# Key loads of attention head 1 in free weight slots, later output-projection prefetch, and reordered PE work around mixing and the feed-forward products

A Trainium2 kernel in Tile, reviewed for correctness before it was run.

## The reference

~~~python
import math
import jax, jax.numpy as jnp
from jax import lax
import numpy as np
D_MODEL = 1024
BATCH = 1
SEQ = 256
DEPTH = 2
DEC_BATCH = 1
DEC_SEQ = 1024
PAST_LEN = 256
GRID_W = 64
POOL_WINDOWS = (2, 4, 8, 16)
N_POOL_GROUPS = len(POOL_WINDOWS)
POOL_WIDTH = D_MODEL // 4
POOL_GROUP = POOL_WIDTH // N_POOL_GROUPS
ATTN_WIDTH = D_MODEL // 2
N_HEADS = 4
V_DIM = ATTN_WIDTH // N_HEADS
QK_DIM = V_DIM // 2
Q_BLOCK = 128
ROPE_BASE = 10000.0
ROPE_AXIS_DIM = QK_DIM // 2
CHUNK = 128
SGU_WIDTH = D_MODEL // 4
SGU_GROUPS = 4
SGU_GROUP_DIM = SGU_WIDTH // SGU_GROUPS
QK_WIDTH = N_HEADS * 2 * QK_DIM
IN_WIDTH = POOL_WIDTH + 2 * QK_WIDTH + ATTN_WIDTH + 2 * SGU_WIDTH
MIX_WIDTH = POOL_WIDTH + ATTN_WIDTH + SGU_WIDTH
SPLITS = (POOL_WIDTH, POOL_WIDTH + QK_WIDTH, POOL_WIDTH + 2 * QK_WIDTH,
          POOL_WIDTH + 2 * QK_WIDTH + ATTN_WIDTH)
D_FF = -(-8 * D_MODEL // (3 * 256)) * 256
N_MOD = 6
EPS = 1e-6
kernel_name = "hybrid_pool_diffattn_sgu_prefix_dit_step"
def rms_norm(x, g):
    xf = x.astype(jnp.float32)
    y = xf * lax.rsqrt(jnp.mean(xf * xf, axis=-1, keepdims=True) + EPS)
    return (y * g.astype(jnp.float32)).astype(x.dtype)
def layer_norm(x, g):
    xf = x.astype(jnp.float32)
    mu = jnp.mean(xf, axis=-1, keepdims=True)
    xc = xf - mu
    y = xc * lax.rsqrt(jnp.mean(xc * xc, axis=-1, keepdims=True) + EPS)
    return (y * g.astype(jnp.float32)).astype(x.dtype)
def ada_modulation(cond, w, b):
    m = jax.nn.silu(cond) @ w + b
    return jnp.split(m[:, None, :], N_MOD, axis=-1)
def multiscale_pool(x):
    L = x.shape[1]
    xf = x.astype(jnp.float32)
    cs = jnp.concatenate([jnp.zeros_like(xf[:, :1]), jnp.cumsum(xf, axis=1)], axis=1)
    t = np.arange(L)
    outs = []
    for g, w in enumerate(POOL_WINDOWS):
        lo = np.clip(t - w // 2, 0, L)
        hi = np.clip(t + w - w // 2, 0, L)
        sl = slice(g * POOL_GROUP, (g + 1) * POOL_GROUP)
        seg = cs[..., sl]
        cnt = jnp.asarray((hi - lo).astype(np.float32))[None, :, None]
        outs.append((seg[:, hi] - seg[:, lo]) / cnt - xf[..., sl])
    return jnp.concatenate(outs, axis=-1).astype(x.dtype)
def axial_rope_tables(L):
    n_rows = L // GRID_W
    rows = np.repeat(np.arange(n_rows), GRID_W).astype(np.float32)
    cols = np.tile(np.arange(GRID_W), n_rows).astype(np.float32)
    inv = 1.0 / (ROPE_BASE ** (np.arange(0, ROPE_AXIS_DIM, 2, dtype=np.float32) / ROPE_AXIS_DIM))
    ar, ac = rows[:, None] * inv[None], cols[:, None] * inv[None]
    return (jnp.asarray(np.cos(ar)), jnp.asarray(np.sin(ar)),
            jnp.asarray(np.cos(ac)), jnp.asarray(np.sin(ac)))
def _rotate(x, cos, sin):
    n = x.shape[-1] // 2
    x1, x2 = x[..., :n], x[..., n:]
    c, s = cos[None, :, None, :], sin[None, :, None, :]
    return jnp.concatenate([x1 * c - x2 * s, x2 * c + x1 * s], axis=-1)
def apply_axial_rope(x, cos_r, sin_r, cos_c, sin_c):
    xf = x.astype(jnp.float32)
    xr = _rotate(xf[..., :ROPE_AXIS_DIM], cos_r, sin_r)
    xc = _rotate(xf[..., ROPE_AXIS_DIM:], cos_c, sin_c)
    return jnp.concatenate([xr, xc], axis=-1).astype(x.dtype)
def diff_attention(q1, q2, k1, k2, v, lam):
    B, Lq = q1.shape[:2]
    nb = Lq // Q_BLOCK
    scale = QK_DIM ** -0.5
    def to_blocks(q):
        return q.reshape(B, nb, Q_BLOCK, N_HEADS, QK_DIM).transpose(1, 0, 2, 3, 4)
    def block(args):
        a1, a2 = args
        s1 = jnp.einsum('bqhd,bkhd->bhqk', a1, k1, preferred_element_type=jnp.float32) * scale
        s2 = jnp.einsum('bqhd,bkhd->bhqk', a2, k2, preferred_element_type=jnp.float32) * scale
        p = jax.nn.softmax(s1, axis=-1) - lam * jax.nn.softmax(s2, axis=-1)
        return jnp.einsum('bhqk,bkhe->bqhe', p.astype(v.dtype), v)
    out = lax.map(block, (to_blocks(q1), to_blocks(q2)))
    return out.transpose(1, 0, 2, 3, 4).reshape(B, Lq, N_HEADS, V_DIM)
def chunk_spatial_gating(uv, g_n, w_s, b_s):
    B, L, _ = uv.shape
    u, v = jnp.split(jax.nn.gelu(uv), 2, axis=-1)
    v = layer_norm(v, g_n).reshape(B, L // CHUNK, CHUNK, SGU_GROUPS, SGU_GROUP_DIM)
    v = jnp.einsum('gpq,bnqgc->bnpgc', w_s, v) + b_s.T[None, None, :, :, None]
    return u * v.reshape(B, L, SGU_WIDTH)
def setup_inputs(seed: int = 0) -> dict:
    key = jax.random.key(seed)
    ks = jax.random.split(key, 32)
    f32 = jnp.float32
    nrm = lambda k, shape, s: (jax.random.normal(k, shape, f32) * s)
    gain = lambda k, shape: 1.0 + 0.02 * jax.random.normal(k, shape, f32)
    return {
        "x_prompt": nrm(ks[0], (BATCH, SEQ, D_MODEL), 1.0),
        "x_sample": nrm(ks[1], (DEC_BATCH, DEC_SEQ, D_MODEL), 1.0),
        "cache_k": nrm(ks[2], (DEC_BATCH, DEPTH, PAST_LEN, N_HEADS, 2 * QK_DIM), 1.0),
        "cache_v": nrm(ks[3], (DEC_BATCH, DEPTH, PAST_LEN, N_HEADS, V_DIM), 1.0),
        "c": nrm(ks[4], (DEC_BATCH, D_MODEL), 1.0),
        "c_ctx": nrm(ks[5], (D_MODEL,), 1.0),
        "norm1_g": gain(ks[6], (DEPTH, D_MODEL)),
        "w_ada": nrm(ks[7], (DEPTH, D_MODEL, N_MOD * D_MODEL), 0.5 * D_MODEL ** -0.5),
        "b_ada": nrm(ks[8], (DEPTH, N_MOD * D_MODEL), 0.02),
        "w_in": nrm(ks[9], (DEPTH, D_MODEL, IN_WIDTH), D_MODEL ** -0.5),
        "w_pool": nrm(ks[10], (DEPTH, N_POOL_GROUPS, POOL_GROUP, POOL_GROUP), POOL_GROUP ** -0.5),
        "pool_scale": gain(ks[11], (DEPTH, POOL_WIDTH)),
        "lam_q1": nrm(ks[12], (DEPTH, QK_DIM), 0.1),
        "lam_k1": nrm(ks[13], (DEPTH, QK_DIM), 0.1),
        "lam_q2": nrm(ks[14], (DEPTH, QK_DIM), 0.1),
        "lam_k2": nrm(ks[15], (DEPTH, QK_DIM), 0.1),
        "subln_g": gain(ks[16], (DEPTH, V_DIM)),
        "sgu_norm_g": gain(ks[17], (DEPTH, SGU_WIDTH)),
        "w_sgu": nrm(ks[18], (DEPTH, SGU_GROUPS, CHUNK, CHUNK), CHUNK ** -0.5),
        "b_sgu": nrm(ks[19], (DEPTH, SGU_GROUPS, CHUNK), 0.02),
        "w_out": nrm(ks[20], (DEPTH, MIX_WIDTH, D_MODEL), MIX_WIDTH ** -0.5),
        "norm2_g": gain(ks[21], (DEPTH, D_MODEL)),
        "w_ffn_in": nrm(ks[22], (DEPTH, D_MODEL, 2 * D_FF), D_MODEL ** -0.5),
        "w_ffn_out": nrm(ks[23], (DEPTH, D_FF, D_MODEL), D_FF ** -0.5),
        "final_g": gain(ks[24], (D_MODEL,)),
    }
def reference(x_prompt, x_sample, cache_k, cache_v, c, c_ctx, norm1_g, w_ada, b_ada, w_in,
              w_pool, pool_scale, lam_q1, lam_k1, lam_q2, lam_k2, subln_g, sgu_norm_g,
              w_sgu, b_sgu, w_out, norm2_g, w_ffn_in, w_ffn_out, final_g):
    def layer(x, l, cond, rope, ctx_k, ctx_v):
        B, L, _ = x.shape
        sh1, sc1, g1, sh2, sc2, g2 = ada_modulation(cond, w_ada[l], b_ada[l])
        h = rms_norm(x, norm1_g[l]) * (1.0 + sc1) + sh1
        p_pool, p_q, p_k, p_v, p_uv = jnp.split(h @ w_in[l], SPLITS, axis=-1)
        pooled = multiscale_pool(p_pool).reshape(B, L, N_POOL_GROUPS, POOL_GROUP)
        y_a = jnp.einsum('blgc,gcd->blgd', pooled, w_pool[l]).reshape(B, L, POOL_WIDTH) * pool_scale[l]
        q = p_q.reshape(B, L, N_HEADS, 2, QK_DIM)
        k = p_k.reshape(B, L, N_HEADS, 2, QK_DIM)
        q1, q2, k1, k2 = q[..., 0, :], q[..., 1, :], k[..., 0, :], k[..., 1, :]
        if rope is not None:
            q1, q2, k1, k2 = (apply_axial_rope(t, *rope) for t in (q1, q2, k1, k2))
        k_cat = jnp.concatenate([k1, k2], axis=-1)
        v = p_v.reshape(B, L, N_HEADS, V_DIM)
        if ctx_k is not None:
            k_all = jnp.concatenate([ctx_k, k_cat], axis=1)
            v_all = jnp.concatenate([ctx_v, v], axis=1)
        else:
            k_all, v_all = k_cat, v
        lam_init = 0.8 - 0.6 * math.exp(-0.3 * l)
        lam = (jnp.exp(jnp.sum(lam_q1[l].astype(jnp.float32) * lam_k1[l].astype(jnp.float32)))
               - jnp.exp(jnp.sum(lam_q2[l].astype(jnp.float32) * lam_k2[l].astype(jnp.float32)))
               + lam_init)
        y_b = diff_attention(q1, q2, k_all[..., :QK_DIM], k_all[..., QK_DIM:], v_all, lam)
        y_b = (rms_norm(y_b, subln_g[l]) * (1.0 - lam_init)).reshape(B, L, ATTN_WIDTH)
        y_c = chunk_spatial_gating(p_uv, sgu_norm_g[l], w_sgu[l], b_sgu[l])
        y = jnp.concatenate([y_a, y_b, y_c], axis=-1) @ w_out[l]
        x = x + g1 * y
        h2 = rms_norm(x, norm2_g[l]) * (1.0 + sc2) + sh2
        gate, up = jnp.split(h2 @ w_ffn_in[l], 2, axis=-1)
        x = x + g2 * ((jax.nn.silu(gate) * up) @ w_ffn_out[l])
        return x, k_cat, v
    cond_ctx = c_ctx[None, :]
    xp = x_prompt
    ks_new, vs_new = [], []
    for l in range(DEPTH):
        xp, k_l, v_l = layer(xp, l, cond_ctx, None, None, None)
        ks_new.append(k_l)
        vs_new.append(v_l)
    y_prompt = rms_norm(xp, final_g)
    new_cache_k = jnp.stack(ks_new, axis=1)
    new_cache_v = jnp.stack(vs_new, axis=1)
    rope = axial_rope_tables(x_sample.shape[1])
    xs = x_sample
    for l in range(DEPTH):
        xs, _, _ = layer(xs, l, c, rope, cache_k[:, l], cache_v[:, l])
    y_sample = rms_norm(xs, final_g)
    return (y_prompt, y_sample, new_cache_k, new_cache_v)
_drawn_inputs = setup_inputs
def setup_inputs(seed=0):
    import zlib
    import numpy as np
    out = dict(_drawn_inputs(seed))
    spreads = {}
    factors = {'cache_k': 2.9,
     'norm1_g': 2.885,
     'pool_scale': 8.0,
     'lam_q1': 4.097,
     'lam_k1': 3.2,
     'lam_q2': 3.876,
     'lam_k2': 5.032,
     'subln_g': 8.0,
     'sgu_norm_g': 8.0,
     'b_sgu': 8.0,
     'norm2_g': 6.611,
     'final_g': 2.843}
    for name, (base, spread) in spreads.items():
        noise = np.random.default_rng([zlib.crc32(name.encode()), seed]).standard_normal(out[name].shape)
        drawn = base * np.exp(spread * noise) if base else spread * noise
        out[name] = __import__('jax').numpy.asarray(drawn.astype(out[name].dtype))
    for name, factor in factors.items():
        out[name] = (out[name] * factor).astype(out[name].dtype)
    return out
~~~

## The kernel before

This version passed the check below.

Parts that the change does not touch are left out, as marked.

~~~python
import math
from contextlib import ExitStack
import numpy as np
import concourse.bass as bass
import concourse.bacc as bacc
import concourse.tile as tile
from concourse import mybir
from concourse.bass_utils import run_bass_kernel_spmd
F32 = mybir.dt.float32
F32R = mybir.dt.float32r
AF = mybir.ActivationFunctionType
ALU = mybir.AluOpType
AX = mybir.AxisListType
PSUM = bass.MemoryType.PSUM
DRAM = bass.MemoryType.DRAM
P = 128
D = 1024
KD = D // P
DEPTH = 2
SEQ = 256
DEC = 1024
T = SEQ + DEC
PAST = 256
NH = 4
DFF = 2816
NF = DFF // P
NKEY = PAST + DEC
GRID_W = 64
EPS = 1e-6
CH = ((0, 256), (256, 512), (768, 512))
COND = (0, 1, 1)
WINDOWS = (2, 4, 8, 16)
PADW = 8 + SEQ + 8 + DEC + 8
PADO = (8, 8 + SEQ + 8, 8 + SEQ + 8 + 512)
SWAP = [(i + 16) % 32 for i in range(32)]
FIRST = 7
PRE = (1, 2, 3, 4, 5)
AFTER = (7, 1, 8, 2, 9, 3, 10, 4, 11, 5, 12, 0) + tuple(range(13, NF))
C_N1, C_N2, C_NF = 0, 16, 32
C_ADA, C_PS, C_SUB, C_BS = 40, 136, 140, 142
C_IW, C_RT = 150, 152
NCOL = 152 + 2 * 16
def build(tc, d):
    nc = tc.nc
    V, S, G, PE = nc.vector, nc.scalar, nc.gpsimd, nc.tensor
    top = ExitStack()
    cp = top.enter_context(tc.tile_pool(name="cp", bufs=1))
    sm = top.enter_context(tc.tile_pool(name="sm", bufs=2))
    wp = top.enter_context(tc.tile_pool(name="wp", bufs=1))
    actp = top.enter_context(tc.tile_pool(name="actp", bufs=1))
    psb = top.enter_context(tc.tile_pool(name="psb", bufs=2, space=PSUM))
    dr = top.enter_context(tc.tile_pool(name="dr", bufs=1, space=DRAM))
# ... lines 53 to 57 left out
    def opened(stack, name, **kw):
        return stack.enter_context(tc.tile_pool(name=nm(name), bufs=1, reuse_waits="tile", **kw))
    def psum():
        return psb.tile([P, 512], F32, tag="b", name=nm("ps"))
    condr = cp.tile([P, KD, 2], F32, name="condr")
    nc.sync.dma_start(condr, d["condT"])
    cols = cp.tile([P, NCOL], F32, name="cols")
    nc.scalar.dma_start(cols, d["cols"])
    ident = cp.tile([P, P], F32, name="ident")
    nc.scalar.dma_start(ident, d["ident"])
    misc = cp.tile([P, 6], F32, name="misc")
# ... lines 69 to 73 left out
    mods = [cp.tile([P, 48, 2], F32, name=f"mod{l}") for l in range(DEPTH)]
    A1 = [cp.tile([P, KD, 2], F32, name=f"A1_{l}") for l in range(DEPTH)]
    A2 = [cp.tile([P, KD, 2], F32, name=f"A2_{l}") for l in range(DEPTH)]
    KS = [dr.tile([2, NH, P, SEQ + NKEY], F32R, name=f"KS{l}") for l in range(DEPTH)]
    QS = [dr.tile([2, NH, P, T], F32R, name=f"QS{l}") for l in range(DEPTH)]
    VS = [dr.tile([T, NH * P], F32, name=f"VS{l}") for l in range(DEPTH)]
    MS = [dr.tile([2, 4, P, T], F32R, name=f"MS{l}") for l in range(DEPTH)]
    XS = dr.tile([D, T], F32, name="XS")
    CS = dr.tile([2, D], F32, name="CS")
    FS = [dr.tile([NF, P, T], F32, name=f"FS{l}") for l in range(DEPTH)]
    def ld(dst, src):
        nc.sync.dma_start(dst.bitcast(F32), src.bitcast(F32))
    def raw_slab(src):
        raw = wp.tile([P, 1024], F32, tag="raw", bufs=2, name=nm("raw"))
# ... lines 88 to 94 left out
    def wtile():
        return wp.tile([P, 2, 1024], F32R, tag="w", bufs=4, name=nm("w"))
    def wraw(src, i):
        if i % 3 == 2 and "rx" in pools:
            raw = pools["rx"].tile([P, 1024], F32, tag="rx", name=nm("raw"))
# ... lines 100 to 108 left out
    def sums(l, f, i, first=False, pre=False):
# ... lines 110 to 114 left out
        def half(raw):
            w = pools["wh"].tile([P, 2, 512], F32R, tag="wh", bufs=3, name=nm("wh"))
# ... lines 117 to 142 left out
    def want(l):
# ... lines 144 to 164 left out
        for f in range(NF):
            add(d["w_fo"][l, f * P:(f + 1) * P])
    def fetch(n):
        while queue and len(ready) < n:
            queue.pop(0)()
    def load_w(n, ahead=4):
        fetch(ahead)
        return [ready.pop(0) for _ in range(n)]
# ... lines 173 to 185 left out
    def act_tiles(nme, last=3):
        return [actp.tile([P, 2, KD, n], F32R, tag=f"act{c}", name=nm(nme))
# ... lines 188 to 204 left out
    def ada_cols(b, sel, row):
        pt = psb.tile([P, 4, 2], F32, tag="b", name=nm("adat"))
# ... lines 207 to 213 left out
    def ada_cond(pool):
        condb = pool.tile([P, 2, D], F32, name=nm("condb"))
# ... lines 216 to 230 left out
    def ada_half(l, j, u, pool, first):
        wt = pool.tile([P, 512], F32, tag="ra", bufs=2, name=nm("ra"))
        nc.sync.dma_start(wt, d["w_adaT"][l, j, :, u * 512:(u + 1) * 512])
        junk = psum()
        for q in range(2):
            o = mods[l][:, j, q:q + 1]
            V.tensor_tensor_reduce(
                out=junk, in0=wt, in1=pools["condh"][:, q], scale=1.0,
                scalar=cols[:, C_ADA + l * 48 + j:C_ADA + l * 48 + j + 1] if first else o,
                op0=ALU.mult, op1=ALU.add, accum_out=o)
    def gain(dst, l, col, g0, k0=0, n=KD):
        for q in range(2):
            V.scalar_tensor_tensor(
# ... lines 244 to 246 left out
    class Norm:
# ... lines 248 to 264 left out
        def stat(self):
            nt = self.n // P
            if len(self.used) == 2:
                V.tensor_add(self.acc[0], self.acc[0], self.acc[1])
            ps = psum()
            for i in range(nt):
                PE.transpose(ps[:, i * P:(i + 1) * P], self.acc[0][:, i * P:(i + 1) * P], ident)
            w = sm.tile([P, 3, 4], F32, tag="nst", name=nm("nst"))
# ... lines 273 to 300 left out
    def norms(pool, xs, bufs=3):
        acc = pool.tile([P, 2, T], F32, tag="ft", bufs=bufs, name=nm("nacc"))
        def tmp():
            return pool.tile([P, 512], F32, tag="nt", bufs=ntb[0], name=nm("nt"))
        return [Norm(tmp, [acc[:, i, t0:t0 + n] for i in range(2)], xs[c], c) for c, (t0, n) in enumerate(CH)]
    def lam_setup(pool):
        lamv = pool.tile([P, DEPTH, 256], F32, name="lamv")
        nc.gpsimd.dma_start(lamv, d["lamv"].partition_broadcast(P))
        e = sm.tile([P, DEPTH, 2], F32, tag="le", name="le")
# ... lines 310 to 316 left out
        for l in range(DEPTH):
            li = 0.8 - 0.6 * math.exp(-0.3 * l)
            t = sm.tile([P, 1], F32, tag="lt", name=nm("lt"))
            V.tensor_sub(t, e[:, l, 0:1], e[:, l, 1:2])
            V.tensor_scalar(nlam[l], t, li, -1.0, op0=ALU.add, op1=ALU.mult)
            V.tensor_scalar_mul(subg[l], cols[:, C_SUB + l:C_SUB + l + 1], 1.0 - li)
    def scores(ps, kb, aq, m, q0, nkey, mid=None):
        for o in range(0, nkey, 512):
            if o == 1024 and mid:
                mid()
            n = min(512, nkey - o)
            for p in range(2):
                PE.matmul(ps[:, o:o + n], lhsT=aq[:, m, q0:q0 + P], rhs=kb[m][1 - p][:, o:o + n],
                          start=(p == 0), stop=(p == 1))
    def row_max(ps, st, m, nkey):
# ... lines 332 to 334 left out
    def combine(l, E, st):
        c = sm.tile([P, 2], F32, tag="ac", name=nm("ac"))
# ... lines 337 to 344 left out
    def keep(pool, o, ps, ss):
        S.copy(o, ps[:, :P])
        j = pool.tile([P, P], F32, tag="oj", bufs=1, name=nm("oj"))
# ... lines 348 to 362 left out
    def load_x(pool, c, src, parts=1):
        t0, n = CH[c]
        x = pool.tile([P, KD, n], F32, name=nm("x"))
# ... lines 366 to 370 left out
    def uv_mm(ps, w, h, i, ks):
        n = 3 * len(ks)
        for j, k in enumerate(ks):
            a, wk = h[:, :, k, i * P:(i + 1) * P], w[k // 2][:, :, (k % 2) * 512:(k % 2 + 1) * 512]
            for x, (y, z) in enumerate(((0, 1), (1, 0), (0, 0))):
                PE.matmul(ps, lhsT=a[:, y], rhs=wk[:, z], start=(k == 0 and x == 0), stop=(k == KD - 1 and x == 2))
    def open_pa():
        st = ExitStack()
# ... lines 379 to 385 left out
    room = actp.tile([P, 16, 512], F32, tag="act2", name=nm("room"))
# ... lines 387 to 391 left out
    def tmp():
        return tp.tile([P, 512], F32, tag="nt", bufs=3, name=nm("nt"))
    def tmp2():
        return tp.tile([P, 512], F32, tag="mt", bufs=3, name=nm("mt"))
    ns = [Norm(tmp, [tp.tile([P, CH[c][1]], F32, name=nm("nacc")) for _ in range(2)], xs[c], c,
               tmp2) for c in range(3)]
    rbs = [room[:, 12, :CH[0][1]], room[:, 13], tp.tile([P, 512], F32, name="rb2")]
# ... lines 399 to 402 left out
    scond = tp.tile([P, KD, 32], F32, name="scond")
    V.memset(scond, 0.0)
    S.activation(scond[:, :, 0:2], condr, AF.Silu)
    sel = tp.tile([P, 32], F32, name="sel")
# ... lines 407 to 413 left out
    rows_sb(1)
    uvw = load_w(1, 1)
    go[0]()
    ada_cols(0, sel[:, 0:2], row[0])
    uv = {(c, i): pa.tile([P, 512], F32, tag="a", bufs=6, name=nm("pa")) for c in (1, 0) for i in range(CH[c][1] // P)}
    for b in range(4):
# ... lines 420 to 425 left out
        for x, (c, i) in enumerate(uv):
            uv_mm(uv[c, i], uvw, hs[c], i, (2 * b, 2 * b + 1))
            if x == 0 and b < 3:
                ada_block(b + 1, scond, ring, row[(b + 1) % 2])
                uvw += load_w(1, 1)
            if x == 1 and b < 3:
                ada_cols(b + 1, sel[:, 0:2], row[(b + 1) % 2])
            if b == 2 and x == 5:
                go[2]()
                ns[2].sqs()
            if x == {0: 1, 3: 0}.get(b):
                ns[2 * b // 3].stat()
            if b == 0 and x == 2:
                rows_sb(0)
                for k in range(2):
                    ns[0].mod_k(k, hs[0], 0, A1, 0)
            if b == 3 and x == 3:
                rows_sb(2)
    hs.append(actp.tile([P, 2, KD, CH[2][1]], F32R, tag="act2", name=nm("h1")))
# ... lines 445 to 450 left out
    for l in range(DEPTH):
# ... lines 452 to 456 left out
        def apsum():
            return pa.tile([P, 512], F32, tag="a", bufs=6, name=nm("pa"))
# ... lines 459 to 486 left out
        def ada_some(n):
            for _ in range(min(n, len(rows))):
                ada_row(l, rows.pop(0), condb)
        sgg = gp.tile([P, 256], F32, name=nm("sgg"))
        nc.gpsimd.dma_start(sgg, d["sgu_g"][l].partition_broadcast(P))
        wsr = raw_slab(d["w_sp"][l])
        wsp = gp.tile([P, 2, 6, P], F32R, name=nm("wsp"))
# ... lines 494 to 499 left out
        def uv_tile(c, i, ps=None):
            if i == 0:
                gl[c] = gp.tile([P, 4, 512], F32, tag="gl", bufs=2, name=nm("gl"))
            if ps is None:
                ps = uv.pop((c, i)) if (c, i) in uv else token_mm(uvw, c, i)
            S.activation(gl[c][:, i], ps, AF.Gelu_apprx_tanh)
        def sgu_norm(c):
            nt = CH[c][1] // P
            g = gl[c]
            mv = sm.tile([P, 4, 2], F32, tag="smv", name=nm("smv"))
            for i in range(nt):
                bs = sm.tile([P, 6], F32, tag="sbs", name=nm("sbs"))
                V.bn_stats(bs, g[:, i, 256:512])
                V.bn_aggr(mv[:, i], bs)
            rs = sm.tile([P, 4], F32, tag="srs", name=nm("srs"))
            rt = sm.tile([P, 4], F32, tag="srt", name=nm("srt"))
            rsqrt(rs[:, :nt], rt[:, :nt], mv[:, :nt, 1], EPS, epst)
            vn[c] = gp.tile([P, 4, 256], F32, tag="vn", name=nm("vn"))
# ... lines 518 to 521 left out
            vh[c] = gp.tile([P, 2, 4, 256], F32R, tag="vh", name=nm("vh"))
# ... lines 523 to 532 left out
        def sgu_out(c):
            n = CH[c][1]
            for j in range(2):
# ... lines 536 to 538 left out
                ev = ap.tile([P, 2, 512], F32R, tag="ev", bufs=2, name=nm("ev"))[:, :, :n]
# ... lines 540 to 542 left out
        def pool_proj(j, w, c):
            if c == 0:
                px[j] = pp.tile([P, PADW], F32, tag="xpd", bufs=2, name=nm("xpd"))
# ... lines 546 to 549 left out
        def pool_sums(j):
            x = px[j]
            sa = pp.tile([P, PADW], F32, tag="sa", name=nm("sa"))
            sb = pooled[j] = pp.tile([P, PADW], F32, tag="sb", name=nm("sb"))
# ... lines 554 to 561 left out
            rt = C_RT + j * 16
            for lo_, ln in ((PADO[0], SEQ), (PADO[1], DEC)):
                for o, r in ((lo_, rt), (lo_ + ln - 8, rt + 8)):
                    V.tensor_mul(sb[:, o:o + 8], sb[:, o:o + 8], cols[:, r:r + 8])
            V.scalar_tensor_tensor(sb[:, 8:PADW - 8], in0=sb[:, 8:PADW - 8], scalar=cols[:, C_IW + j:C_IW + j + 1],
                                   in1=x[:, 8:PADW - 8], op0=ALU.mult, op1=ALU.subtract)
        def pool_out(j, c):
            n = CH[c][1]
            scl = cols[:, C_PS + l * 2 + j:C_PS + l * 2 + j + 1]
            hl = gp.tile([P, 2, 512], F32R, tag="ph", name=nm("ph"))[:, :, :n]
            split(hl[:, 0], hl[:, 1], pooled[j][:, PADO[c]:PADO[c] + n])
            def fin():
                ps = apsum()[:, :n]
                mm3(ps, [(wsp[:, 0, 4 + j], wsp[:, 1, 4 + j], hl[:, 0], hl[:, 1])])
                ev = ap.tile([P, 2, 512], F32R, tag="ev", bufs=2, name=nm("ev"))[:, :, :n]
# ... lines 577 to 581 left out
        ca, cb, cc = seq
        n0 = len(uv)
        for x in range(n0):
            uv_tile(*uv_order[x])
# ... lines 586 to 589 left out
        sgu_mix(ca)
        ck = load_w(1)[0]
        for i in range(2):
            nc.gpsimd.dma_start(KS[l][i, :, :, SEQ:SEQ + PAST].rearrange("h p t -> p h t"),
                                ck[:, i].rearrange("p (h t) -> p h t", h=NH))
        w = load_w(1)[0]
        pool_proj(0, w, 0)
        pool_proj(0, w, 1)
        sgu_out(ca)
        sgu_norm(cb)
        pool_proj(0, w, 2)
        w = load_w(1)[0]
        pool_sums(0)
        ada_some(1)
# ... lines 604 to 610 left out
        ada_some(1)
        vw = load_w(4)
        todo = {1: [lambda: sgu_mix(cc)], 2: [lambda: sgu_out(cc), lambda: pool_sums(1)]}
        fins = []
        vt_order = [(c, i) for c in range(3) for i in range(CH[c][1] // P)]
        def v_out(c, i, ps):
            t0 = CH[c][0] + i * P
            vt = ap.tile([P, 512], F32, tag="vt", bufs=2, name=nm("vt"))
# ... lines 619 to 622 left out
        for x in range(8):
# ... lines 624 to 626 left out
            if fins:
                fins.pop(0)()
            if 2 <= x < 5 or x == 7:
                fins.append(pool_out(x // 5, (x - 2) % 5))
            ada_some(1)
        last2(vw, vt_order[8:], v_out)
        fins.pop(0)()
        def qk_evict(ps, h, c, isq):
            t0, n = CH[c]
            sc = 0.125 if isq else 1.0
            ev = ap.tile([P, 2, 512], F32R, tag="ev", bufs=2, name=nm("ev"))[:, :, :n]
            if c == 0:
                if not isq:
                    kr = ap.tile([P, 512], F32, tag="vt", bufs=2, name=nm("kr"))[:, :n]
# ... lines 641 to 643 left out
            else:
                o = t0 - SEQ
                src = qp.tile([P, 512], F32, tag="qc", bufs=2, name=nm("qc"))
                V.tensor_mul(src, ps, cos[:, o:o + n])
                sh = qp.tile([P, 512], F32, tag="qs", bufs=2, name=nm("qs"))
# ... lines 649 to 654 left out
            for i in range(2):
                if isq:
                    nc.gpsimd.dma_start(QS[l][i, h, :, t0:t0 + n], ev[:, i])
                else:
                    k0 = 0 if c == 0 else PAST + t0
                    nc.gpsimd.dma_start(KS[l][i, h, :, k0:k0 + n], ev[:, i])
        def qk_step(ws, isq, c, h, ps):
            ps = ps[:, :CH[c][1]]
            proj(ps, ws[h], hs[c])
            return lambda: qk_evict(ps, h, c, isq)
        ws = load_w(4)
        for h in range(NH):
            qk_step(ws, False, 0, h, apsum())()
            if h < 2:
                fins.append(pool_out(1, h + 1))
            if h:
                fins.pop(0)() if fins else None
        sub.close()
        qp = opened(ph, "qp")
        cos = qp.tile([P, DEC], F32, name=nm("cos"))
        nc.sync.dma_start(cos, d["cos"])
        sin = qp.tile([P, DEC], F32, name=nm("sin"))
        nc.sync.dma_start(sin, d["sin"])
        for c in (1, 2):
            for h in range(NH):
                qk_step(ws, False, c, h, apsum())()
                if c == 2:
                    fetch(h + 1)
                elif c == 1:
                    ada_some(1)
        ada_some(len(rows))
        cs.close()
        kx = ExitStack()
        kp = opened(kx, "kp", side="right")
        def load_kb(pool, h, k0, n, tag, bufs):
            kb = []
            for m in range(2):
                row = []
                for i in range(2):
                    t = pool.tile([P, n], F32R, tag=tag, bufs=bufs, name=nm("kb"))
                    for r in range(2):
                        ld(t[r * 64:(r + 1) * 64], KS[l][i, h, m * 64:(m + 1) * 64, k0:k0 + n])
                    row.append(t)
                kb.append(row)
            return kb
        def load_q(h, t0):
            aq = kp.tile([P, 2, 256], F32R, tag="aq", bufs=2, name=nm("aq"))
            for m in range(2):
                for i in range(2):
# ... lines 704 to 707 left out
        o_ctx = op.tile([P, 8, P], F32, tag="o", name=nm("o"))
        st_ctx = op.tile([P, 8, 4], F32, tag="st", name=nm("st"))
        var = op.tile([P, 2, NH, 8], F32, tag="var", name=nm("var"))
        rinv = op.tile([P, 2, NH, 8], F32, tag="rinv", name=nm("rinv"))
        vtmp = op.tile([P, 2, NH, 8], F32, tag="vtmp", name=nm("vtmp"))
        def ctx_scores(h):
            kb = load_kb(cxp, h, 0, SEQ, "kbp", 8)
            aq = load_q(h, 0)
            vp = cxp.tile([P, 2, P], F32, tag="vp", bufs=2, name=nm("vp"))
            nc.sync.dma_start(vp, VS[l][0:SEQ, h * P:(h + 1) * P].rearrange("(a p) e -> p a e", p=P))
            Es = []
            for i in range(2):
                Et = cxp.tile([P, 2, SEQ], F32, tag="E", bufs=3, name=nm("E"))
                E = [Et[:, m] for m in range(2)]
                sp = apsum()
                st = st_ctx[:, 2 * h + i]
                for m in range(2):
                    scores(sp[:, m * SEQ:], kb, aq, m, i * P, SEQ)
                for m in range(2):
                    row_max(sp[:, m * SEQ:], st, m, SEQ)
                    row_exp(E[m], sp[:, m * SEQ:], st, m, SEQ)
                combine(l, E, st)
                Es.append(E)
            return Es, vp
        def ctx_t(Es):
# ... lines 733 to 735 left out
            pt = cxp.tile([P, 512], F32, tag="pt", bufs=2, name=nm("pt"))
# ... lines 737 to 744 left out
        def mix_tile(c):
            mix[c] = actp.tile([P, 2, KD, CH[c][1]], F32R, tag=f"act{c}", name=nm("mix"))
        def ctx_out(b):
            dst = [mix[0][:, i, 2 + 2 * b:4 + 2 * b].rearrange("p k n -> p (k n)") for i in range(2)]
            out_norm(l, o_ctx[:, b * 4:b * 4 + 4], *dst)
        ws = load_w(4)
        for h in range(NH):
            qk_step(ws, True, 0, h, apsum())()
        for h in range(NH + 1):
            qk_step(ws, True, 1 + h // NH, h % NH, apsum())()
            if h:
                pt = ctx_t(Es)
                vp_ = vp
            if h < NH:
                Es, vp = ctx_scores(h)
            if h:
                ctx_v(h - 1, pt, vp_)
        late = qk_step(ws, True, 2, 1, psum())
        mix_tile(0)
        out_scale(rinv[:, 0, 0], vtmp[:, 0, 0], var[:, 0, 0], st_ctx[:, :, 2])
# ... lines 765 to 779 left out
        stt = op.tile([P, NH, 8, 4], F32, tag="stt", name=nm("stt"))
# ... lines 781 to 783 left out
        def piece(j, stg):
            if j not in tiles:
                return
            T_ = tiles[j]
            vg = lambda a: T_["box"]["vt"][a // 5][:, a % 5]
            i, st = T_["i"], T_["st"][:, T_["i"]]
            if stg[0] == "t":
                b = int(stg[1])
                T_["tp", b] = psum()
                for x in range(min(4, 10 - 4 * b)):
                    PE.transpose(T_["tp", b][:, x * P:(x + 1) * P],
                                 T_["E"][0][:, (4 * b + x) * P:(4 * b + x + 1) * P], ident)
            elif stg[0] == "c" and stg != "comb":
                b = int(stg[1])
                n = min(4, 10 - 4 * b) * P
                T_["pt", b] = boxes["bp"].tile([P, 512], F32, tag="pt", bufs=3, name=nm("pt"))
                S.copy(T_["pt", b][:, :n], T_["tp", b][:, :n])
            elif stg[0] == "v":
                b = int(stg[1])
                if b == 0:
                    T_["po"] = psum()
                weigh(T_["po"], T_["pt", b], vg, 4 * b, min(4, 10 - 4 * b), 10)
            elif stg == "out":
                keep(boxes["bp"], T_["box"]["o"][:, i], T_["po"], var[:, 1, T_["h"], i:i + 1])
                del tiles[j]
            elif stg[0] == "s":
                m = int(stg[1])
                T_["S", m] = sps.tile([P, 1536], F32, tag=stg, bufs=1, name=nm("S"))
                scores(T_["S", m], T_["kb"], T_["aq"], m, (i % 2) * P, NKEY,
                       (lambda: piece(j - 2, "t1")) if m == 1 and (j < 8 or j % 8) else None)
            elif stg[0] == "m":
                row_max(T_["S", int(stg[1])], st, int(stg[1]), NKEY)
            elif stg[0] == "e":
                m = int(stg[1])
                T_["E"].append(ep.tile([P, NKEY], F32, tag=f"E{m}", bufs=3 - 2 * m, name=nm("E")))
                row_exp(T_["E"][m], T_["S", m], st, m, NKEY)
            elif stg == "comb":
                combine(l, T_["E"], st)
        NQ = 8 * NH
        mix_ld = [(c, y) for c in range(3) for y in range(4)]
        for j in range(NQ + 3):
            if j < NQ:
                h, i = divmod(j, 8)
                if i == 0:
                    aq = load_q(h, SEQ)
                    kb = load_kb(kp, h, SEQ, NKEY, "kb", 5)
                    box = {}
                elif i % 2 == 0:
                    aq = aq_next
                if i % 2 and i < 7:
                    aq_next = load_q(h, SEQ + (i + 1) * P)
                if j == 2:
                    open_rest()
                if i == 0:
                    if j == 0:
                        wt = wp.tile([P, 2, 1024], F32R, tag="w", bufs=4, name=nm("vt"))
                        vt = [wt[:, x, :5 * P].bitcast(F32).rearrange("p (a e) -> p a e", e=P) for x in range(2)]
                    else:
                        vt = [boxes["bp"].tile([P, 5, P], F32, tag="vt", bufs=3, name=nm("vt")) for _ in range(2)]
                    box["vt"] = vt
                    hc = slice(h * P, (h + 1) * P)
                    for x, n, src in ((0, 2, d["cv"][l, :, hc]), (2, 3, VS[l][SEQ:SEQ + 3 * P, hc]),
                                      (5, 5, VS[l][SEQ + 3 * P:, hc])):
                        nc.gpsimd.dma_start(vt[x // 5][:, x % 5:x % 5 + n],
                                            src.rearrange("(a p) e -> p a e", p=P))
                if (j and i == 0) or j == 2:
                    box["o"] = boxes["bo"].tile([P, 8, P], F32, tag="o", bufs=NH - 1, name=nm("o")) \
                        if h < NH - 1 else op.tile([P, 8, P], F32, tag="o", name=nm("o"))
                    o_all.append(box["o"])
                if j > 2 and mix_ld:
                    c, y = mix_ld.pop(0)
                    t0, n = CH[c]
                    for x in range(2):
                        nc.gpsimd.dma_start(mix[c][:, x, (0, 1, 6, 7)[y]].bitcast(F32),
                                            MS[l].bitcast(F32)[x, y, :, t0:t0 + n])
                tiles[j] = dict(h=h, i=i, kb=kb, aq=aq, box=box, st=stt[:, h], E=[])
            new = j < NQ and j % 8 == 0 and j > 0
            piece(j, "s0")
            piece(j, "m0")
            if j != 1 and j != 2:
                piece(j - 1, "e1")
            piece(j - 3, "v2")
            piece(j - 3, "out")
            piece(j - 2, "t0")
            piece(j - 2, "c0")
            if j != 1 and j != 2:
                piece(j - 1, "comb")
            if new or j >= NQ:
# ... lines 872 to 884 left out
            piece(j - 2, "c2")
            piece(j - 2, "v1")
            if j < 2:
                late()
                piece(j, "e1")
                piece(j, "comb")
                late = qk_step(ws, True, 2, 2 + j, psum())
            if j == 1:
                late()
            if j in (5, 8, 11, 14):
                fetch(j // 3)
            if j in (3, 5):
                ctx_out(j // 2 - 1)
        man.close()
        ph2.close()
        kx.close()
        xp, xq, tq = ExitStack(), ExitStack(), ExitStack()
        fs = ExitStack()
        fps = opened(fs, "fps", space=PSUM)
        xgp = opened(tq, "xg", side="right")
        xg = [xgp.tile([P, 4, 512], F32, tag="xg", bufs=4, name=nm("xg")) for _ in range(4)]
# ... lines 906 to 920 left out
        def fpsum(n):
            return fps.tile([P, 512], F32, tag="f", bufs=6, name=nm("f"))[:, :n]
        def add_x(c, m, ps, g0):
            V.scalar_tensor_tensor(xs[c][:, m], in0=ps, scalar=mods[l][:, g0 + m, COND[c]:COND[c] + 1],
                                   in1=xs[c][:, m], op0=ALU.mult, op1=ALU.add)
        def w_out(c, m, w):
            ps = fpsum(CH[c][1])
            proj(ps, w, mix[c])
            add_x(c, m, ps, 2 * KD)
        out_scale(rinv[:, 1], vtmp[:, 1], var[:, 1], stt[:, :, :, 2])
        def mix_out(c, h):
            b = c - 1
            out_mul(o_all[h][:, b * 4:b * 4 + 4], rinv[:, 1, h, b * 4:b * 4 + 4])
            out_norm(l, o_all[h][:, b * 4:b * 4 + 4],
                     mix[c][:, 0, 2 + h], mix[c][:, 1, 2 + h])
        ws = load_w(4)
        for m in range(4):
            w_out(0, m, ws[m])
            mix_out(1 + m // 2, 2 * (m % 2))
            mix_out(1 + m // 2, 2 * (m % 2) + 1)
        ab.close()
        fa = ExitStack()
        ntb[0] = 3
        early = [(l, j) for j in range(4 * KD, 5 * KD)]
        late = [(l, j) for j in range(5 * KD, 6 * KD)]
        if l == 0:
            late += [(1, j) for j in range(2 * KD)]
        halves = [(a, j, u, x == 0) for b in (early, late) for x, u in enumerate((0, 1) if b is early else (1, 0))
                  for a, j in b]
# ... lines 950 to 952 left out
        def ada_halves(n):
            for _ in range(min(n, len(halves))):
                a, j, u, first = halves.pop(0)
                if pools.get("u") != u:
                    pools["u"] = u
                    t = pools["condh"] = fpa.tile([P, 2, 512], F32, tag="ch", name=nm("condh"))
# ... lines 959 to 968 left out
            elif j == 3:
                nc.gpsimd.dma_start(XS[:, :CH[0][1]].rearrange("(k p) t -> p k t", p=P), x0)
        room = pools["wh"].tile([P, 2, 512], F32, tag="wh", bufs=3, name=nm("room"))
        turn = [0]
        def sq_tmp():
            turn[0] += 1
            return room[:, turn[0] % 2]
        for c in (1, 2):
            for m in range(4):
                w_out(c, m, ws[m])
                if c == 2:
                    fetch(m + 1)
                ada_halves(2)
        ws = load_w(4)
        ns = []
        for c in range(3):
            acc = accp.tile([P, 2, 512], F32, tag="acc", bufs=2, name=nm("nacc"))
            ns.append(Norm(sq_tmp, [acc[:, i, :CH[c][1]] for i in range(2)], xs[c], c))
        h2 = act_tiles("h2")
# ... lines 988 to 990 left out
        for c in range(3):
            for m in range(4):
                w_out(c, 4 + m, ws[m])
                if c == 2:
                    fetch(m + 1)
                if c == 0:
                    ns[c].sq(m, G)
                    if m == 3:
                        ns[c].sq(4, G)
                else:
                    ns[c].sq(2 * m, G)
                    ns[c].sq(2 * m + 1, V)
                    if c == 1 and m == 0:
                        for k in range(5, KD):
                            ns[0].sq(k, V)
# ... lines 1006 to 1019 left out
        def gtile(n=512):
            return fpa.tile([P, 512], F32, tag="g", bufs=3, name=nm("sg"))[:, :n]
        def copied(ps):
            t = fpa.tile([P, 512], F32, tag="cp", bufs=3, name=nm("pc"))
# ... lines 1024 to 1042 left out
        def act_sums(j):
            if j == 0:
                pre.close()
                xq.close()
                tt[2] = opened(fa, "t2").tile([P, 2, 4, 512], F32R, name=nm("T"))
                tt["q"] = [pools["wh"].tile([P, 2, 512], F32, tag="wh", bufs=3, name=nm("q")) for _ in range(2)]
# ... lines 1049 to 1054 left out
            t34.append(xgp.tile([P, 2, 2, 512], F32R, tag="xg", bufs=4, name=nm("T")))
# ... lines 1056 to 1061 left out
        def product(ps, a, b, first=True):
            i = 0
            for (wh, wl), (xh, xl) in zip(a, b):
                for y, z in ((wl, xh), (wh, xl), (wh, xh)):
                    PE.matmul(ps, lhsT=y, rhs=z, start=(first and i == 0), stop=(i == 11),
                              skip_group_check=not first)
                    i += 1
        b11, b21 = part(h2[1], 0), part(h2[1], 1)
        def product1(wg):
            ps = fpsum(512)
            product(ps, quarter(wg, 0), b11)
# ... lines 1073 to 1080 left out
        for f in range(FIRST):
            w = load_w(2)
            pg = ctx_gate(w[0])
            if f in PRE:
                p1 = product1(w[0])[2]
                if f == 1:
                    ns[2].stat()
# ... lines 1088 to 1099 left out
        def kept(f, c, tag):
            t0, n = CH[c]
            t = fpa.tile([P, 512], F32, tag=tag, bufs=3, name=nm("kt"))
            nc.sync.dma_start(t, FS[l][f, :, t0:t0 + n])
            return t
        def seven(f, wg, pa_, p1, s24, wh, rest, more, ctx, lead):
# ... lines 1106 to 1118 left out
            u3 = copied(pa_)
            nxt = product1(load_w(1, 1)[0]) if more else None
            mark = V.tensor_add(u3, u3, pc)
            if ctx:
                ada_after(mark, 1)
            if ctx and not more:
                ctx_up((a21, wh), f, pg)
            product(pa_, wh, t4, False)
            mark = V.tensor_mul(g1, g1, pa_)
            keep_ft(f, 1, g1)
            ada_after(mark, 1)
            if ctx and more:
                ctx_up((a21, wh), f, pg)
            fetch(1)
            product(pc, quarter(s24, 1), b22, False)
            g2 = gtile()
# ... lines 1135 to 1138 left out
            ada_after(mark, 1)
            return nxt
        def five(f):
            s24, wh = load_w(1, 1)[0]
            p1, g1 = kept(f, 2, "cp"), kept(f, 1, "g")
            pa_, pc = fpsum(512), fpsum(512)
            product(pa_, quarter(s24, 0), t2)
            u2 = fpa.tile([P, 512], F32, tag="cp", bufs=3, name=nm("pc"))
            V.tensor_add(u2, p1, pa_)
            s31 = load_w(1, 1)[0]
            product(pc, quarter(s31, 1), t1)
            u3 = fpa.tile([P, 512], F32, tag="cp", bufs=3, name=nm("pc"))
            V.tensor_add(u3, p1, pc)
            product(pa_, quarter(s31, 0), t3, False)
            ada_after(V.tensor_add(u3, u3, pa_), 1)
            product(pc, quarter(s24, 1), b22, False)
            g2 = gtile()
            V.tensor_add(g2, u2, pc)
            S.activation(g2, g2, AF.Silu)
            V.tensor_mul(g2, g2, u3)
            keep_ft(f, 2, g2)
            fetch(1)
            product(pa_, quarter(wh, 0), t4, False)
            V.tensor_add(p1, p1, pa_)
            V.tensor_mul(g1, g1, p1)
            keep_ft(f, 1, g1)
        s24, s31 = load_w(2, 2)
        seven(FIRST - 1, *product1(w[0]), s24, quarter(w[1], 1), s31, False, False, True)
        nxt = None
        for f, g in zip(AFTER, AFTER[1:] + (None,)):
            if f in PRE:
                five(f)
                continue
            lead = nxt is None
            if lead:
                nxt = product1(load_w(1, 1)[0])
            s24, wh = load_w(1, 1)[0]
            def rest():
                return load_w(2, 2)
            nxt = seven(f, *nxt, s24, quarter(wh, 0), rest, g is not None and g not in PRE, f >= FIRST, lead)
        ada_halves(len(halves))
        fa.close()
        pools.clear()
        tq.close()
        for c in range(3):
            t0, n = CH[c]
            xs[c] = opened(xp, f"x{c}", side="right").tile([P, KD, n], F32, name=nm("x"))
# ... lines 1186 to 1190 left out
        def load_ft(i):
            if i % 3 == 1:
                ft = fp.tile([P, 2, 2, T], F32R, name=nm("ft"), tag="fd")
            else:
                ft = actp.tile([P, 2, 2, T], F32R, tag=f"act{1 + i % 3 // 2}", name=nm("ft"))
# ... lines 1196 to 1201 left out
        def ffn_out(f0, fts):
            ws = load_w(2)
            last = f0 == NF - 2
            seq = (0, 1, 2)
            order = [(c, m) for c in seq for m in range(KD)] if last else \
                    [(c, m) for m in range(KD) for c in range(3)]
            if last:
                nn = norms(fp, xs, 1)
                hn = act_tiles("h1", 2) if l + 1 < DEPTH else None
                room = actp.tile([P, 16, 512], F32, tag="act2", name=nm("room"))
# ... lines 1212 to 1217 left out
            for c, m in order:
                t0, n = CH[c]
                ps = fpsum(n)
                mm3(ps, [wslice(ws[i], m) + (fts[i][:, 0, t0:t0 + n], fts[i][:, 1, t0:t0 + n])
                         for i in range(2)])
                add_x(c, m, ps, 5 * KD)
                if last:
                    nn[c].sq(m, V if m >= 6 else G)
                    if c != seq[0]:
                        pn = nn[seq[seq.index(c) - 1]]
                        sp = 3 + (c == 2 and l + 1 < DEPTH)
                        if m == sp:
                            pn.stat()
                        if m == min(sp + 2, 7):
                            finish(pn, hn)
                        if todo:
                            todo.pop(0)()
                    elif m == 0:
                        warm = sm.tile([P, 1], F32, tag="lt", name=nm("warm"))
# ... lines 1237 to 1239 left out
        def finish(n, hn, l=l):
            t0, w = CH[n.c]
            n.rows()
            if l + 1 < DEPTH:
                nc.sync.dma_start(XS[:, t0:t0 + w].rearrange("(k p) t -> p k t", p=P), n.x)
                if n.c == 2:
                    hn.append(actp.tile([P, 2, KD, w], F32R, tag="act2", name=nm("h1")))
# ... lines 1247 to 1256 left out
        for i in range(NF // 2 - 1):
            ffn_out(2 * i, fds.pop(0))
            if i + 2 < NF // 2:
                fds.append(load_ft(i + 2))
        fts = fds.pop(0)
        nn, hn = ffn_out(NF - 2, fts)
        fs.close()
        if l + 1 < DEPTH:
            hs = hn
            uvw = load_w(4)
        else:
            nn[2].stat()
# ... lines 1269 to 1274 left out
def rope_tables():
    n_rows = DEC // GRID_W
    rows = np.repeat(np.arange(n_rows), GRID_W).astype(np.float32)
    colsv = np.tile(np.arange(GRID_W), n_rows).astype(np.float32)
# ... lines 1279 to 1288 left out
def pool_consts():
    iw = np.zeros((P, 2), np.float32)
    rt = np.zeros((P, 2, 16), np.float32)
    t = np.arange(SEQ)
    for g, w in enumerate(WINDOWS):
        cnt = np.clip(t + w - w // 2, 0, SEQ) - np.clip(t - w // 2, 0, SEQ)
        j, o = g // 2, (g % 2) * 64
        iw[o:o + 64, j] = 1.0 / w
# ... lines 1297 to 1299 left out
def host_inputs(i):
# ... lines 1301 to 1314 left out
    o["w_vuv"] = f(vuv.transpose(0, 4, 1, 3, 2, 5).reshape(DEPTH, 2, 4, P, D))
    o["w_out"] = kt(a["w_out"])
    fi = a["w_ffn_in"].reshape(DEPTH, KD, P, 2, NF, P)
    o["w_fi"] = f(fi.transpose(0, 4, 3, 2, 1, 5).reshape(DEPTH, NF, 2, P, D))
# ... lines 1319 to 1325 left out
    o["sgu_g"] = f(a["sgu_norm_g"])
    o["ckT"] = f(a["cache_k"][0].transpose(0, 3, 2, 1).reshape(DEPTH, P, NH * PAST))
    o["cv"] = f(a["cache_v"][0].reshape(DEPTH, PAST, NH * P))
    o["lamv"] = f(np.stack([a["lam_q1"], a["lam_k1"], a["lam_q2"], a["lam_k2"]], 1).reshape(DEPTH, -1))
    cols = np.zeros((P, NCOL), np.float32)
# ... lines 1331 to 1346 left out
OUTS = {"yT": (D, T), "nk": (DEPTH, NH, P, SEQ), "nv": (DEPTH, SEQ, NH * P)}
def kernel(**inputs):
# ... lines 1349 to 1351 left out
    for k, v in arrays.items():
        d[k] = nc.dram_tensor(k, v.shape, F32, kind="ExternalInput").ap()
    for k, s in OUTS.items():
        d[k] = nc.dram_tensor(k, s, F32, kind="ExternalOutput").ap()
# ... lines 1356 to 1360 left out
    nk = np.asarray(r["nk"]).transpose(0, 3, 1, 2)[None]
    nv = np.asarray(r["nv"]).reshape(1, DEPTH, SEQ, NH, P)
    return (np.ascontiguousarray(y[None, :SEQ]), np.ascontiguousarray(y[None, SEQ:]),
            np.ascontiguousarray(nk), np.ascontiguousarray(nv))
~~~

## The change

The change keeps the tensor engine fed at three seams. Head 1 of the sample attention takes three of its four key tiles from idle weight slots, so its keys load while head 0 runs, and the output-projection weights are prefetched near the end of attention. The mix normalisation of the sample chunks moves one step later behind the context projection, with one chunk-1 projection pulled forward to cover it. The five-product step now starts the next block's first product before its own last one.

~~~diff
--- before.py
+++ after.py
@@ -685,14 +685,17 @@
         ada_some(len(rows))
         cs.close()
         kx = ExitStack()
         kp = opened(kx, "kp", side="right")
-        def load_kb(pool, h, k0, n, tag, bufs):
+        def load_kb(pool, h, k0, n, tag, bufs, own=4):
             kb = []
             for m in range(2):
                 row = []
                 for i in range(2):
-                    t = pool.tile([P, n], F32R, tag=tag, bufs=bufs, name=nm("kb"))
+                    if 2 * m + i < own:
+                        t = pool.tile([P, n], F32R, tag=tag, bufs=bufs, name=nm("kb"))
+                    else:
+                        t = wtile().rearrange("p a b -> p (a b)")[:, :n]
                     for r in range(2):
                         ld(t[r * 64:(r + 1) * 64], KS[l][i, h, m * 64:(m + 1) * 64, k0:k0 + n])
                     row.append(t)
                 kb.append(row)
@@ -825,9 +828,9 @@
             if j < NQ:
                 h, i = divmod(j, 8)
                 if i == 0:
                     aq = load_q(h, SEQ)
-                    kb = load_kb(kp, h, SEQ, NKEY, "kb", 5)
+                    kb = load_kb(kp, h, SEQ, NKEY, "kb", 5, 1 if h == 1 else 4)
                     box = {}
                 elif i % 2 == 0:
                     aq = aq_next
                 if i % 2 and i < 7:
@@ -890,10 +893,10 @@
                 piece(j, "comb")
                 late = qk_step(ws, True, 2, 2 + j, psum())
             if j == 1:
                 late()
-            if j in (5, 8, 11, 14):
-                fetch(j // 3)
+            if j > 24 and j % 2:
+                fetch((j - 23) // 2)
             if j in (3, 5):
                 ctx_out(j // 2 - 1)
         man.close()
         ph2.close()
@@ -932,13 +935,19 @@
             b = c - 1
             out_mul(o_all[h][:, b * 4:b * 4 + 4], rinv[:, 1, h, b * 4:b * 4 + 4])
             out_norm(l, o_all[h][:, b * 4:b * 4 + 4],
                      mix[c][:, 0, 2 + h], mix[c][:, 1, 2 + h])
+        left = [(c, h) for c in (1, 2) for h in range(NH)]
+        def mix_two():
+            for _ in range(min(2, len(left))):
+                mix_out(*left.pop(0))
         ws = load_w(4)
         for m in range(4):
             w_out(0, m, ws[m])
-            mix_out(1 + m // 2, 2 * (m % 2))
-            mix_out(1 + m // 2, 2 * (m % 2) + 1)
+            if m:
+                mix_two()
+        w_out(1, 0, ws[0])
+        mix_two()
         ab.close()
         fa = ExitStack()
         ntb[0] = 3
         early = [(l, j) for j in range(4 * KD, 5 * KD)]
@@ -974,9 +983,10 @@
             turn[0] += 1
             return room[:, turn[0] % 2]
         for c in (1, 2):
             for m in range(4):
-                w_out(c, m, ws[m])
+                if (c, m) != (1, 0):
+                    w_out(c, m, ws[m])
                 if c == 2:
                     fetch(m + 1)
                 ada_halves(2)
         ws = load_w(4)
@@ -1156,19 +1166,20 @@
             V.tensor_add(g2, u2, pc)
             S.activation(g2, g2, AF.Silu)
             V.tensor_mul(g2, g2, u3)
             keep_ft(f, 2, g2)
-            fetch(1)
+            nxt = product1(load_w(1, 1)[0])
             product(pa_, quarter(wh, 0), t4, False)
             V.tensor_add(p1, p1, pa_)
             V.tensor_mul(g1, g1, p1)
             keep_ft(f, 1, g1)
+            return nxt
         s24, s31 = load_w(2, 2)
         seven(FIRST - 1, *product1(w[0]), s24, quarter(w[1], 1), s31, False, False, True)
         nxt = None
         for f, g in zip(AFTER, AFTER[1:] + (None,)):
             if f in PRE:
-                five(f)
+                nxt = five(f)
                 continue
             lead = nxt is None
             if lead:
                 nxt = product1(load_w(1, 1)[0])
~~~

## The check

The check is the build for the chip, then a run in the instruction-level simulator with its race detector on. The run must end, and the outputs must be finite and agree with the reference within bounds. The ways it can end:

A. it passes
B. a data race: two accesses to the same memory (SBUF, PSUM or DRAM) that nothing orders, a PSUM bank conflict among them
C. a semaphore race: a wait that different increments can meet, or an increment or clear that is not ordered with a wait and can change what the wait sees
D. deadlock or hang: instructions wait on each other for ever, whether the build finds the cycle, the simulator stops, or the run times out
E. NaN or inf turns up in an output or on the way
F. wrong values: finite, but they differ from the reference by more than the check allows
G. a read of memory that was never written or still holds another tile's data, or an access out of bounds
H. the build refuses the kernel: no space, an operand or instruction that the hardware rules do not allow, or a check of the builder such as low-precision accumulation
I. the chip stops the program with an error

## The review, before the run

**Slots of tag `w` (4 buffers), attention.** `ws = load_w(4)` takes all four slots for the query weights and leaves `ready` empty.
- At j=0 `wt` needs a slot. `ws[0]` was last read by step (2,0) before the loop, so that slot frees.
- `ws[1]`, `ws[2]` and `ws[3]` are last read by the (2,1), (2,2) and (2,3) steps, all issued by j=1.
- At j=8 `own=1` sends 2m+i = 1, 2, 3 to `wtile()`. That makes `wt` plus three, exactly four.
- `wt` is read until piece `v2` of tile 7 at j=10, and nothing asks for a fifth slot before j=25.
- The old fetches at j=5, 8, 11 and 14 would have collided with this, and they are removed.

**Slots of tag `kb` (5 buffers).** Head 0 takes four and head 1 one. Head 2 takes four, from head 0's tiles, which are dead after j=7. Head 3 takes head 1's slot, then three of head 2's, as heads always waited before.

**The borrowed view.** `wtile().rearrange("p a b -> p (a b)")[:, :n]` is 2048 float32r per partition, cut to 1280. The two `r` loads write all 128 partitions and all 1280 columns, so `scores` reads nothing unwritten. The dtype stays F32R, and `ld` bitcasts both sides as for the other key tiles. Dependencies follow the underlying tile; `ev` and `vt` are already used as views in this way. `rearrange` called directly on a tile is not shown elsewhere, but `MS[l].bitcast(F32)[...]` shows that tiles take access-pattern methods.

**Place of least trust: `fetch((j - 23) // 2)`.** The values are j=25→1, 27→2, 29→3, 31→4 and 33→5. The fifth fetch asks for a `w` slot while four unread `w_out` weights hold all of them. Its release comes later in code, at `w_out(2, 0, ws[0])`.
- No other `w` tile is first written in between, so tag order blocks nothing.
- The load holds one of two `raw` slots, and no other raw user appears before the release.
- `w_out` on `ws[0..3]`, `mix_out` and `ada_halves` do not depend on the fifth tile, so they run past it. There is no cycle.
- The first `load_w(4)` pops the first four. The fifth is `w_out` weight m=4 and stays first in `ready`, so `fetch(1)` at c=2, m=0 does nothing and the second `load_w(4)` gets m=4..7 in order.

**Mixing.** `left` holds eight pairs. m=1, 2, 3 consume six: all of chunk 1, then (2,0) and (2,1). `w_out(1, 0, ws[0])` therefore sees a complete `mix[1]`. The last `mix_two()` does (2,2) and (2,3) before `ab.close()`. The loop skips (1,0) only for the projection and still calls `ada_halves(2)`, so `add_x` runs once per (c, m). `xs[1]` must exist before `ab.close()`; its `xg` tiles are opened well above, and `add_x` already refers to `xs`.

**Feed-forward.** Every f in `PRE` is followed in `AFTER` by a non-`PRE` block (8, 9, 10, 11, 12), so no returned product is lost.
- The item that `load_w(1, 1)` takes in `five` is the one `fetch(1)` loaded there before. Queue order and the `w`, `wh` and raw allocation order are unchanged.
- `five` allocates no PSUM tile or `cp` tile after this point, so the `f` and `cp` orders are unchanged too. The new product has its own bank, so its start flag cannot clear `pa_`, which still accumulates t4. The PSUM page confines that clear to one 2 KiB bank.
- `u2` and `u3` have had their last reads in code when the new `cp` tile is needed, so three buffers suffice. If it waited for `p1` instead, `p1`'s last use does not need the copy.
- `lead` becomes False for f=8..12. With `ctx` True, that path already runs for f=13..21, including `more` False at f=21.

**Numerics.** The operands and the accumulation order inside each sum are unchanged. No new SBUF or PSUM space is reserved.

Chances: A 0.87, B 0.01, C 0.005, D 0.05, E 0.005, F 0.02, G 0.01, H 0.025, I 0.005.

Forecast: A

## The result

The version deadlocked.

~~~text
DeadlockException: Deadlock detected!
Tile raw_971_5383 (needed by I-5384, InstDMACopy from kernel.py::88) is waiting for a slot of tag 'raw' of pool 'wp' (bufs=2); all of that tag's slots are held by raw_909_4882, raw_964_5342.
Tile w_910_4884 (needed by I-4885, InstTensorCopy from kernel.py::91) is waiting for a slot of tag 'w' of pool 'wp' (bufs=4); all of that tag's slots are held by w_804_4440, w_833_4564, w_862_4688, w_890_4807.
If the tiles on a line above must be live at the same time, raise bufs= for their tag or give some of them another tag.
  line 1367, in kernel: with tile.TileContext(nc) as tc:
~~~

## The repair

A later version passed the same check. Against the failing version:

~~~diff
--- before.py
+++ after.py
@@ -888,19 +888,19 @@
             piece(j - 2, "c2")
             piece(j - 2, "v1")
             if j < 2:
                 late()
                 piece(j, "e1")
                 piece(j, "comb")
                 late = qk_step(ws, True, 2, 2 + j, psum())
             if j == 1:
                 late()
-            if j > 24 and j % 2:
+            if 24 < j < 32 and j % 2:
                 fetch((j - 23) // 2)
             if j in (3, 5):
                 ctx_out(j // 2 - 1)
         man.close()
         ph2.close()
         kx.close()
         xp, xq, tq = ExitStack(), ExitStack(), ExitStack()
         fs = ExitStack()
         fps = opened(fs, "fps", space=PSUM)
~~~

## Why

The fault is `if j > 24 and j % 2:` with `fetch((j - 23) // 2)`. The loop is `for j in range(NQ + 3)` with `NQ = 8 * NH` = 32, so j ends at 34. The condition holds at j = 25, 27, 29, 31 and 33, and the calls are fetch(1) to fetch(5). Tag `w` has `bufs=4`. `ready` starts empty, so the first four calls fill every slot and the fifth asks for one more.

The names in the message fit that count.
- The four holders and the waiter are w_804, w_833, w_862, w_890 and w_910, with gaps of 29, 29, 28 and 20 names.
- Their numbers 4440, 4564, 4688, 4807 and 4884 give gaps of 124, 124, 119 and 77.
- Trips 27 and 29 call `load_q` for `aq_next`. Trip 31 has i = 7 and does not, which fits one name and five numbers fewer.
- From j = 32 no new tile has scores, which fits the smaller last gap.

So w_910 and its source raw_909 belong to j = 33.

In code order, the waiter I-4885, the copy into w_910, comes first. The holders are the first four output-projection weights. Each has its last read in `w_out(2, m, ws[m])`, in the loop far below j = 33. The waiter is therefore earlier in code than the reads that would free its slot, and this is the inverted wait.

The `raw` line follows from it. raw_909 keeps its slot until it has been copied into w_910. From raw_964 the names up to raw_971 fit one trip of m: a `w` tile, `ra`, `ps`, `ra`, `ps` from `ada_halves(2)`, and `f` from `w_out`. So these are two successive fetches of the `c == 2` loop. The first call there, fetch(1), finds the fifth weight already in `ready`, so m = 1 and m = 2 are likely. raw_964 cannot be emptied, because its `w` tile must be first written after w_910. raw_971 then finds both slots taken. The last reads of both its holders are earlier in code and are themselves held up by the wait for w_910's slot, so that wait is a consequence.

The repair changes only the condition, to `24 < j < 32`. The calls stop at fetch(4), which matches the four slots. `load_w(4)` pops all four. The fifth weight is then first asked for by `fetch(m + 1)` at c = 2, m = 0, after `w_out(2, 0, ws[0])`, so its request follows the last read of the slot it needs. This cures the inversion; it does not merely quiet the check. No buffer was added.

The rest of the change stands unaltered in the version that passed: the borrowed `wtile()` key tiles, `mix_two`, the early `w_out(1, 0, ws[0])`, and `five` returning `nxt`. None of it had to be changed for the check to pass; whether any of it takes part in the link discussed next is not shown.

The evidence does not settle which link keeps `w_out(2, 0, ws[0])` from running. raw_964 was given a slot while I-4885 still waited, so some later work did go past. The engine of I-4885 is in left-out lines, and so are the bodies of `split` and `out_norm`. A likely link is that work needed for `mix[2]` or for the PSUM release stands behind the blocked copy on its engine, but no line shown proves it.

## On a chip

No program came out of the build, so nothing reaches a chip. If the same order were issued by hand with semaphores, a copy waiting for a release that cannot come would be an unsatisfiable set of waits, which the Trainium skill's page "Debugging Trainium Hangs" names as a cause of hangs; that case was not run.

## The review in hindsight

The review went to the right line. It listed 33→5, saw that the fifth fetch meets four unread weights, and placed the release later in code. It then closed the suspicion with "`w_out` on `ws[0..3]`, `mix_out` and `ada_halves` do not depend on the fifth tile, so they run past it. There is no cycle." Beside the tag order of `w` and the `raw` slots, the review weighed only data dependence here. It assumes that the copy into the fifth tile blocks nothing else, without knowing its engine or what shares that engine. D was left at 0.05.

The printed code gave a warning without the left-out lines. The `c == 2` loop calls `fetch(m + 1)` after `w_out(c, m, ws[m])`, and the removed calls at j = 5, 8, 11 and 14 stop at `fetch(4)`. The call at j = 33 is a prefetch that asks for a `w` slot before the code has finished reading any holder. With the link unknown, that inversion deserved a large chance for D.

The clearance of the key tiles in `w` slots, the mixing order and the `five` hand-over agrees with the repaired version, which keeps all three and passes.

## What to carry to other kernels

When a prefetch moves, evaluate its trigger on every trip, the drain trips of a software pipeline included, and compare the highest count with the tag's `bufs`. For each request, find the last read of the slot it needs; if that read comes later in code, treat it as a likely deadlock unless every step up to that read is shown to be free of the waiter, engine order included. In the message, place each waiter and its holders in code order: a waiter that precedes its holders' last reads is the first suspect, and the other lines may follow from it.
